# A change to a kernel

A Trainium2 kernel in Tile. Each change is traced through the code before it is run; then its result is given, and at the end why.

## The inputs

From the reference program:

~~~python
D_MODEL = 1024
BATCH = 1
SEQ = 256
DEPTH = 2
HEAD_DIM = 64
N_MOBA_HEADS = 8
N_FOX_HEADS = 8
N_ATTN_HEADS = N_MOBA_HEADS + N_FOX_HEADS
ATTN_WIDTH = N_ATTN_HEADS * HEAD_DIM
ROPE_DIMS = HEAD_DIM // 4
ROPE_THETA = 500000.0
MOBA_BLOCK = 256
MOBA_TOPK = 3
MOBA_QCHUNK = 64
FOX_QBLOCK = 128
FOX_BIAS_MEAN = 2.0
D_RNN = 1280
N_RNN_BLOCKS = 10
RNN_BLOCK_W = D_RNN // N_RNN_BLOCKS
CONV_WIDTH = 4
RG_C = 8.0
D_FF = 2816
N_EXPERTS = 8
TOP_K = 2
D_EXPERT = 3584
MOE_BLOCK = 256
N_EVEN_LAYERS = (DEPTH + 1) // 2
N_ODD_LAYERS = DEPTH // 2
NORM_EPS = 1e-6
kernel_name = "hybrid_moba_fox_rglru_moe"
~~~

The reference program's inputs, by name, type and shape:

~~~text
x: float32 [1, 256, 1024]
c: float32 [1, 1024]
w_ada: float32 [2, 1024, 6144]
b_ada: float32 [2, 6144]
norm_g: float32 [2, 4, 1024]
attn_w_in: float32 [1, 1024, 3080]
fox_b_f: float32 [1, 8]
attn_w_out: float32 [1, 1024, 1024]
ffn_w_gate: float32 [1, 1024, 2816]
ffn_w_up: float32 [1, 1024, 2816]
ffn_w_down: float32 [1, 2816, 1024]
lru_w_in: float32 [1, 1024, 2560]
lru_conv_w: float32 [1, 4, 1280]
lru_conv_b: float32 [1, 1280]
lru_w_a: float32 [1, 10, 128, 128]
lru_b_a: float32 [1, 1280]
lru_w_x: float32 [1, 10, 128, 128]
lru_b_x: float32 [1, 1280]
lru_lambda: float32 [1, 1280]
lru_w_out: float32 [1, 1280, 1024]
moe_w_router: float32 [1, 1024, 8]
moe_b_router: float32 [1, 8]
moe_w_gate: float32 [1, 8, 1024, 3584]
moe_w_up: float32 [1, 8, 1024, 3584]
moe_w_down: float32 [1, 8, 3584, 1024]
~~~

## The kernel

This version passes the check below. Parts that the changes do not touch are left out, as marked.

~~~python
from contextlib import ExitStack
import concourse.bass as bass
import concourse.tile as tile
from concourse.bass import ds
from concourse import mybir
from concourse._compat import with_exitstack
F32 = mybir.dt.float32
F32R = mybir.dt.float32r
BF16 = mybir.dt.bfloat16
U32 = mybir.dt.uint32
I32 = mybir.dt.int32
AF = mybir.ActivationFunctionType
# ... lines 13 to 15 left out
P = 128
D = 1024
S = 256
KT = 8
EPS = 1e-6
NEG = -1.0e30
N_RNN = 10
N_EXP = 8
N_CH = 7
SUB = 1024
WARM = [14, 4, 2]
# ... lines 27 to 34 stand in the diff
    ("lam", 10), ("router", 64), ("router_b", 8), ("wf", 64), ("bf", 1),
    ("ident", 128), ("mask", 256), ("utri", 128), ("iota", 128),
    ("iota8", 8), ("caps", 8), ("fold", 64),
]
SM = {}
_o = 0
for _n, _w in SM_SPEC:
    SM[_n] = (_o, _w)
    _o += _w
SM_COLS = _o
CAPS = [256, 128, 128, 64, 64, 64, 64]
def phases(chunks):
    out, prev = [], None
    for u, c in chunks:
        out += [(u, c, 0), (u, c, 1)]
        if prev:
            out.append((*prev, 2))
# ... lines 52 to 63 left out
def dense_plan():
    def ada(layer, s):
        return [("ada", layer, s, j) for j in range(KT)]
# ... lines 67 to 77 left out
    plan = []
    for i in range(4):
        plan += [("ada", 0, w, 2 * i + j) for w in (1, 0) for j in range(2)]
        plan += [("v", h, i) for h in range(2)]
# ... lines 82 to 86 left out
    plan += att[:8] + mix(att[8:16], late[:8]) + mix(att[16:], late[8:])
# ... lines 88 to 93 left out
    plan += mix(ffn, ada(1, 1) + ada(1, 0) + ada(1, 2) + ada(1, 4) + ada(1, 3))
    lru = []
    for n in range(10):
        if n in (2, 6):
            lru.append(("ax", n // 4))
        lru.append(("lu", n))
    lru += [("ax", 2)] + [("lg", n) for n in range(10)] + [("lo", n) for n in range(10)]
    a5 = ada(1, 5)
    plan += lru[:20] + a5[:2] + lru[20:24] + a5[2:4] + lru[24:28]
    plan += a5[4:6] + lru[28:30] + a5[6:] + lru[30:] + [("pad",)]
    assert len(plan) % 2 == 0
    return plan
@with_exitstack
def trunk_kernel(ctx, tc, xin, cbc, sm_d, at_d, wd, wm, out, stage=9):
    nc = tc.nc
    ctx.enter_context(tc.manual_schedule())
    V, A, T, G, SY = nc.vector, nc.scalar, nc.tensor, nc.gpsimd, nc.sync
    const = ctx.enter_context(tc.tile_pool(name="const", bufs=1))
    raws = ctx.enter_context(tc.tile_pool(name="raws", bufs=NRAW))
    hl = ctx.enter_context(tc.tile_pool(name="hl", bufs=1))
    tmp = ctx.enter_context(tc.tile_pool(name="tmp", bufs=2))
    ps = ctx.enter_context(tc.tile_pool(name="ps", bufs=1, space=PSUM))
    def bank(tag, bufs=1, dt=F32, shape=(P, 512)):
        return ps.tile(list(shape), dt, name=tag, tag=tag, bufs=bufs)
    def wbank():
        return bank("B", 4)
# ... lines 120 to 130 left out
    ident = C("ident")
    class Stream:
        def __init__(s, pages, kinds):
            s.pages, s.kinds = pages, kinds
            s.dma_at = 0
            s.at = 0
            s.raw = {}
            s.ready = []
            s.held = s.live = 0
            s.spare, s.cap, s.act = [], NHL0, True
            s.free, s.used = list(range(NHL)), []
        def load(s):
            while s.dma_at < len(s.pages):
                if s.live < NRAW:
                    make = None
                    tiles = [raws.tile([P, 2 * SUB], F32, name="raw")]
                    s.live += 1
                elif s.spare:
                    make = s.spare.pop(0)
                    tiles = make[0]()
                else:
                    return
# ... lines 153 to 162 stand in the diff
            make, subs = s.raw[s.at // 2]
            src = subs[s.at % 2]
            s.at += 1
            if s.at % 2 == 0:
                if make is None:
                    s.live -= 1
# ... lines 169 to 175 stand in the diff
                V.tensor_tensor_reduce(src, src, cond, 1.0, 0.0, op0=ALU.mult, op1=ALU.add,
                                       accum_out=modc[:, col:col + 1])
            elif kind[0] != "pad":
# ... lines 179 to 191 stand in the diff
            del s.used[:n]
        def fill(s, cap=None, ada=2):
            cap = s.cap if cap is None else cap
            s.load()
            while s.at < len(s.kinds):
                k = s.kinds[s.at][0]
                if k in ("ada", "pad"):
                    if ada <= 0:
                        break
                    ada -= 1
                elif len(s.ready) + s.held >= cap or not s.free:
# ... lines 203 to 205 left out
        def next(s, want=None):
            while not s.ready:
                s.step()
            hi, lo, kind = s.ready.pop(0)
            assert want is None or kind[0] == want, (kind, want)
            s.held += 1
            return hi, lo, kind
# ... lines 213 to 215 left out
    plan = dense_plan()
    n_dense = wd.shape[0]
    assert n_dense == len(plan) // 2
    pages = [lambda i=i: wd[i] for i in range(n_dense)]
    kinds = list(plan)
# ... lines 221 to 227 left out
    if stage >= 4:
        for u, c, w in MOE_PHASES:
            for h in range(2):
                i = c * 6 + w * 2 + h
                pages.append((lambda i=i: wm[0:1, i]) if u == 0 else ranked(u - 1, i))
                kinds += [("gud"[w],)] * 2
    ws = Stream(pages, kinds)
# ... lines 235 to 240 left out
    def pre_mod(layer, sc, sh, gi, ab=None, c=slice(0, 8)):
        a, b = ab or [const.tile([P, 8], F32, name=n, bufs=1) for n in ("modA", "modB")]
        m, bias = mods(layer, sc)
        V.scalar_tensor_tensor(a[:, c], m[:, c], 1.0, bias[:, c], op0=ALU.add, op1=ALU.add)
        V.tensor_tensor(a[:, c], a[:, c], norm_g(layer, gi)[:, c], op=ALU.mult)
        m, bias = mods(layer, sh)
        V.tensor_tensor(b[:, c], m[:, c], bias[:, c], op=ALU.add)
        return a, b
    rows = {}
    gcol = {}
    def gate_cols(layer, which, gi):
        g = gcol["g"] = tmp.tile([P, 8], F32, name="gcol", bufs=1)
        m, bias = mods(layer, which)
        V.tensor_tensor(g, m, bias, op=ALU.add)
        V.tensor_tensor(g, g, norm_g(layer, gi), op=ALU.mult)
    def gate_steps(pool, tag):
        g = gcol["g"]
        grow = rows["g"] = pool.tile([P, D], F32, name="grow", tag=tag, bufs=1)
        for h in range(2):
            b = wbank()
            for k in range(4):
                T.matmul(b[:, k * P:(k + 1) * P], g[:, h * 4 + k:h * 4 + k + 1].to_broadcast([P, P]),
                         ident, start=True, stop=True)
                yield
            A.activation(grow[:, h * 512:(h + 1) * 512], b, AF.Copy)
    def gate_rows():
        for _ in gate_steps(const, "grow"):
            pass
    def rstd(parts):
        v = tmp.tile([P, 1], F32, name="var", bufs=4)
        V.scalar_tensor_tensor(v, parts[:, 0:1], EPS, parts[:, 1:2], op0=ALU.add, op1=ALU.add)
# ... lines 272 to 274 left out
    def sumsq(src_halves):
        parts = tmp.tile([P, 2], F32, name="parts", bufs=4)
        for h in range(2):
            sq = tmp.tile([P, 512], BF16, name="sq", bufs=1)
            A.activation(sq, src_halves[h], AF.Square, scale=1.0 / 32, accum_out=parts[:, h:h + 1])
        return parts
    def new_xs():
        return const.tile([P, 2, D], F32, name="xs", tag="xs", bufs=1)
    def pre_norm(tt, xs):
        r = rstd(sumsq([x[:, tt, :512], x[:, tt, 512:]]))
        for h in range(2):
            c = slice(h * 512, (h + 1) * 512)
            V.tensor_scalar(xs[:, tt, c], x[:, tt, c], r, None, op0=ALU.mult)
        return r
    def post_norm(tt, y):
        r = rstd(sumsq(y))
        yg = tmp.tile([P, D], F32, name="yg", bufs=1)
        for h in range(2):
            V.tensor_tensor(yg[:, h * 512:(h + 1) * 512], y[h], rows["g"][:, h * 512:(h + 1) * 512],
                            op=ALU.mult)
        for h in range(2):
            c = slice(h * 512, (h + 1) * 512)
            V.scalar_tensor_tensor(x[:, tt, c], yg[:, c], r, x[:, tt, c], op0=ALU.mult, op1=ALU.add)
    def transposes(xs, tt, banks):
        for k in range(KT):
            T.transpose(banks[k // 2][:, (k % 2) * 256 + tt * P:(k % 2) * 256 + (tt + 1) * P],
                        xs[:, tt, k * P:(k + 1) * P], ident)
    def split(hi, lo, v32, act=False):
        if act:
            A.activation(hi, v32, AF.Copy)
        else:
            V.tensor_copy(hi, v32)
        V.tensor_tensor(lo, v32, hi.bitcast(F32), op=ALU.subtract)
    def new_hT():
        return [const.tile([P, KT, S], F32R, name=n, tag=n, bufs=1) for n in ("hThi", "hTlo")]
    def make_hT(banks, a, b, pool, hT, ks=range(KT), act=False):
        for k in ks:
            v32 = pool.tile([P, S], F32, name="v32", bufs=2)
            A.activation(v32, banks[k // 2][:, (k % 2) * 256:(k % 2) * 256 + 256], AF.Identity,
                         scale=a[:, k:k + 1], bias=b[:, k:k + 1])
            split(hT[0][:, k], hT[1][:, k], v32, act)
        return hT
    def mm3(o, lh, ll, rh, rl, start, stop):
        T.matmul(o, lh, rh, start=start, stop=False)
        T.matmul(o, lh, rl, start=False, stop=False)
        T.matmul(o, ll, rh, start=False, stop=stop)
    def wstat(o, w, hi, lo):
        wh, wl, _ = w
        for k in range(KT):
            c = slice(k * P, (k + 1) * P)
            mm3(o, wh[:, c], wl[:, c], hi[:, k], lo[:, k], k == 0, k == KT - 1)
    def y_banks():
        return [[bank("y0"), bank("y1")], [bank("t", 2), bank("t", 2)]]
    def down(Y, tt, yh, yl, w, start, stop):
        for h in range(2):
            c = slice(h * 512, (h + 1) * 512)
            mm3(Y[tt][h], yh, yl, w[0][:, c], w[1][:, c], start, stop)
    def warm(b, w, n):
        for _ in range(n):
            T.matmul(b, w[:, :P], w[:, :512], start=True, stop=True)
    def finish(Y, last, nxt):
        for tt in range(2):
            for h in range(2):
                c = slice(h * 512, (h + 1) * 512)
                for i, (w, yh, yl, st) in enumerate(last):
                    mm3(Y[tt][h], yh(tt), yl(tt), w[0][:, c], w[1][:, c], st, i == len(last) - 1)
        for tt in range(2):
            post_norm(tt, Y[tt])
        if not nxt:
            return None, None
        rs = []
        xs, banks = new_xs(), [wbank() for _ in range(4)]
        warm(banks[3], last[-1][0][0], WARM[0])
        for tt in range(2):
            rs.append(pre_norm(tt, xs))
            transposes(xs, tt, banks)
        return banks, rs
# ... lines 352 to 356 left out
    for j in range(2, 8):
        for kind in "qk":
            qk[kind, j] = [poolA.tile([P, S], F32R, name=f"{kind}{n}{j}") for n in ("hi", "lo")]
# ... lines 360 to 365 left out
    poolH = pb.enter_context(tc.tile_pool(name="poolH", bufs=1))
    at = poolH.tile([P, 640], F32, name="at")
    cosT, sinT, rot = at[:, 0:256], at[:, 256:512], at[:, 512:640]
# ... lines 369 to 372 left out
    A.activation(cond, cond, AF.Silu)
    xs = new_xs()
    banks = [wbank() for _ in range(4)]
    for tt in range(2):
# ... lines 377 to 379 left out
    hi, lo = hT
    vb = [[bank("y0"), bank("y1")], [bank("t", 2), bank("t", 2)]]
    for i in range(4):
        for _ in range(4):
            ws.step()
        kk = range(2 * i, 2 * i + 2)
        ab = pre_mod(0, 1, 0, 0, ab, slice(2 * i, 2 * i + 2))
# ... lines 387 to 389 left out
        for h in range(2):
            w = ws.next("v")
            for k in kk:
                c = slice((k % 2) * 512, (k % 2) * 512 + 512)
                for tt in range(2):
                    t = slice(tt * P, tt * P + P)
                    mm3(vb[h][tt], hi[:, k, t], lo[:, k, t], w[0][:, c], w[1][:, c], k == 0, k == 7)
        ws.release(2)
        if i == 2:
            ws.load()
            SY.dma_start(at, at_d)
    ws.fill(2)
    for h in range(2):
        c = slice(h * 512, h * 512 + 512)
        for tt in range(2):
            A.activation(vhi[:, tt, c], vb[h][tt], AF.Copy)
        for tt in range(2):
# ... lines 407 to 410 left out
    split(wf_hi, wf_lo, C("wf"))
    V.tensor_copy(id8, ident[:8, :8])
# ... lines 413 to 419 left out
        V.tensor_tensor(q32, t2, q32, op=ALU.add)
# ... lines 421 to 437 left out
        A.activation(e1, e1, AF.Exp, scale=-1.0)
        A.activation(za, za, AF.Exp, scale=-1.0)
        V.tensor_scalar(e2, e1, 1.0, None, op0=ALU.add)
        A.activation(za, za, AF.Ln, bias=1.0)
        A.activation(s8, e2, AF.Ln)
        yield
        V.scalar_tensor_tensor(z, z, 0.0, za, op0=ALU.min, op1=ALU.subtract)
        V.tensor_scalar(e2, e2, -1.0, None, op0=ALU.add)
        V.tensor_scalar(z, z, -8.0, None, op0=ALU.mult)
        V.tensor_scalar(msk, e2, 0.0, None, op0=ALU.is_equal)
        V.tensor_tensor_scan(za, ones8, z, 0.0, op0=ALU.mult, op1=ALU.add)
        V.tensor_tensor(e3, e2, msk, op=ALU.add)
# ... lines 450 to 452 left out
        V.tensor_tensor(s8, s8, e1, op=ALU.mult)
        V.tensor_tensor(s8, s8, e3, op=ALU.mult)
        V.tensor_tensor(e1, e1, msk, op=ALU.mult)
        V.tensor_tensor(s8, s8, e1, op=ALU.add)
        yield
        V.tensor_scalar(e2, lam, -1.0, 0.0, op0=ALU.mult, op1=ALU.max)
        V.tensor_tensor(s8, s8, e2, op=ALU.add)
        V.tensor_scalar(s4, s8, 4.0, None, op0=ALU.mult)
# ... lines 461 to 481 left out
        ws.done(ada=QA[i])
# ... lines 483 to 487 left out
    poolB = pb.enter_context(tc.tile_pool(name="poolB", bufs=1))
# ... lines 489 to 492 left out
    for i in range(2):
        ph, pl = pt4[:, 2 * i], pt4[:, 2 * i + 1]
# ... lines 495 to 497 left out
    def scores(p):
        (qh, ql), (kh, kl) = qk["q", p], qk["k", p]
        mx = poolB.tile([P, 4], F32, name="mx", bufs=2)
        res = []
# ... lines 502 to 521 left out
    def exps(res, mx):
        sums = poolB.tile([P, 4], F32, name="sums", bufs=2)
# ... lines 524 to 530 left out
    def norms(res, sums):
        for hh in range(2):
            for tt in range(2):
                c = slice(0, P) if tt == 0 else slice(P, 384)
                r = sums[:, hh * 2 + tt:hh * 2 + tt + 1]
                A.activation(res[hh][:, c], res[hh][:, c], AF.Copy, scale=r)
    def turn(p, res):
        for hh in range(2):
            pr = res[hh]
            b = wbank()
            T.transpose(b[:, 0:P], pr[:, P:2 * P], ident)
            T.transpose(b[:, P:2 * P], pr[:, 0:P], ident)
            T.transpose(b[:, 2 * P:3 * P], pr[:, 2 * P:3 * P], ident)
            ph, pl = pts[hh]
            A.activation(ph[:, :384], b[:, :384], AF.Copy)
            V.tensor_tensor(pl[:, :384], b[:, :384], ph[:, :384].bitcast(F32), op=ALU.subtract)
    def heads_out(p):
        b = wbank()
        c = slice(p * P, p * P + P)
        for hh in range(2):
            ph, pl = pts[hh]
            for kt in range(2):
                t = slice(kt * 256, kt * 256 + 256)
                mm3(b[:, hh * 256:hh * 256 + 256], vhi[:, kt, c], vlo[:, kt, c], ph[:, t], pl[:, t],
# ... lines 555 to 557 left out
        for hh in range(2):
            r = slice(hh * 64, hh * 64 + 64)
            src = b[r, hh * 256:hh * 256 + 256]
            A.activation(oh[r], src, AF.Copy)
        for hh in range(2):
            r = slice(hh * 64, hh * 64 + 64)
            src = b[r, hh * 256:hh * 256 + 256]
            V.tensor_tensor(ol[r], src, oh[r].bitcast(F32), op=ALU.subtract)
        return oh, ol
    Y = y_banks()
# ... lines 568 to 570 left out
    for p in range(10):
# ... lines 572 to 575 left out
        if p < 8:
            res, mx = scores(p)
        if 0 <= p - 1 < 8:
            turn(p - 1, probs.pop(p - 1))
        if p < 8:
            sums = exps(res, mx)
            ws.fill(0, QB[p])
            V.reciprocal(sums, sums)
        if 0 <= p - 2 < 7:
            w = ws.next("wo")
            oh, ol = outs.pop(p - 2)
# ... lines 587 to 590 left out
        if p < 8:
            norms(res, sums)
            probs[p] = res
        ws.done(int(0 <= p - 2 < 7), ada=QC[p])
    w = ws.next("wo")
    oh, ol = outs.pop(7)
    ma, mb = pre_mod(0, 4, 3, 2)
    banks, _ = finish(Y, [(w, o_of(oh), o_of(ol), False)], stage > 1)
# ... lines 599 to 605 left out
    poolH = pa.enter_context(tc.tile_pool(name="poolF", bufs=1))
    hi, lo = make_hT(banks, ma, mb, poolH, new_hT())
    ws.done(1)
    Y = y_banks()
    for c in range(6):
        n = 4 if c < 5 else 2
        bs = [wbank() for _ in range(n)]
        acts = []
        for j in range(n):
            w = ws.next("fg")
            wstat(bs[j][:, :S], w, hi, lo)
            ws.done()
        for j in range(n):
            w = ws.next("fu")
            wstat(bs[j][:, S:], w, hi, lo)
            sg = poolH.tile([P, S], F32, name="sg", bufs=2)
            A.activation(sg, bs[j][:, :S], AF.Silu)
# ... lines 623 to 626 left out
            split(ah, al, a32, True)
            acts.append((ah, al))
# ... lines 629 to 641 left out
        else:
            last = []
            for j in range(n):
                last.append((ws.next("fd"), part(acts[j][0]), part(acts[j][1]), False))
            ma, mb = pre_mod(1, 1, 0, 0)
            banks, _ = finish(Y, last, stage > 2)
# ... lines 648 to 652 left out
    def lend(make, last):
        ws.spare.append((make, len(plan) + 2 * last))
    def spare(tag, w=2 * SUB, pool=None, bufs=1):
        return (pool or poolM).tile([P, w], F32, name="raw", tag=tag, bufs=bufs)
    pa = ExitStack()
    poolR = pa.enter_context(tc.tile_pool(name="poolR", bufs=1))
# ... lines 659 to 661 left out
    hi, lo = make_hT(banks, ma, mb, poolR, new_hT())
    ws.done(len(last))
# ... lines 664 to 666 left out
    def conv_step(n, b):
        u = b[:, :S]
        cv = conv[:, n]
        A.activation(cv, u, AF.Identity, scale=cw[:, 30 + n:31 + n], bias=cb_[:, n:n + 1])
        for j in (2, 1, 0):
            sft = 3 - j
            V.scalar_tensor_tensor(cv[:, sft:], u[:, :S - sft], cw[:, j * 10 + n:j * 10 + n + 1], cv[:, sft:],
                                   op0=ALU.mult, op1=ALU.add)
    chl = {}
    def conv_split(n):
        ch = poolR.tile([P, S], F32R, name="ch", bufs=2)
        cl = poolR.tile([P, S], F32R, name="cl", bufs=2)
        split(ch, cl, conv[:, n], True)
        chl[n] = ch, cl
    def gates_mm(n):
        w = axw[n // 4]
        b = wbank()
        ch, cl = chl.pop(n)
        for g in range(2):
            c = slice((n % 4) * 256 + g * P, (n % 4) * 256 + g * P + P)
            mm3(b[:, g * S:(g + 1) * S], w[0][:, c], w[1][:, c], ch, cl, True, True)
        return b
    def gates_act(n, b):
        A.activation(rg[n // 5][:, n % 5], b[:, :S], AF.Sigmoid, bias=C("rb_a")[:, n:n + 1])
        ig = poolR.tile([P, S], F32, name="ig", bufs=2)
        A.activation(ig, b[:, S:], AF.Sigmoid, bias=C("rb_x")[:, n:n + 1])
# ... lines 693 to 696 left out
    def recur(g):
        r, a_, c = rg[g], aa[g], conv[:, 5 * g:5 * g + 5]
        A.activation(r, r, AF.Sqrt)
        V.scalar_tensor_tensor(r, a_, 1.0, r, op0=ALU.add, op1=ALU.mult)
        V.tensor_tensor(r, r, c, op=ALU.mult)
        V.memset(a_[:, :, 0:1], 0.0)
        V.tensor_tensor_scan(*[t.rearrange("p n s -> p (n s)") for t in (c, a_, r)], 0.0,
                             op0=ALU.mult, op1=ALU.add)
    def gated(a, z):
# ... lines 706 to 709 left out
        split(*[t[:, a - 5 * g:z - 5 * g] for t in ys[g]], conv[:, a:z], True)
    def exp_tanh(f, dst, scale, g):
        for i in range(5):
            n = 5 * g + i
            A.activation(dst[g][:, i], rg[g][:, i], f, scale=scale[:, n:n + 1])
    def gelu(n):
        A.activation(ge[:, n:n + 2], gbk.pop(n).rearrange("p (a b) -> p a b", a=2), AF.Gelu_apprx_tanh)
# ... lines 717 to 727 left out
    for n in range(2 * N_RNN):
        if n in (2, 6, N_RNN):
            axw.append(ws.next("ax"))
        if n < N_RNN:
            w = ws.next("lu")
            b = wbank()
            wstat(b[:, :S], w, hi, lo)
        else:
            m = n - N_RNN
            w = ws.next("lg")
            if m % 2 == 0:
                b = gbk[m] = wbank()
            wstat(b[:, (m % 2) * S:(m % 2 + 1) * S], w, hi, lo)
# ... lines 741 to 745 left out
            conv_step(n, b)
        if 2 <= n < N_RNN + 2:
            gates_act(n - 2, gb)
        if n < N_RNN:
            ws.done()
        else:
            for f in beside.get(m, []):
                f()
            ws.act = m not in ONV
            ws.done(ada=4)
    ws.act = True
# ... lines 757 to 764 stand in the diff
    for n in range(N_RNN):
        w = ws.next("lo")
        yh, yl = [t[:, n % 5] for t in ys[n // 5]]
        def part(t):
            return lambda tt: t[:, tt * P:(tt + 1) * P]
        if n < 8:
            for tt in range(2):
                down(Y, tt, part(yh)(tt), part(yl)(tt), w, n == 0, False)
            if n == 4:
                gate_rows()
            ws.done()
        else:
            last.append((w, part(yh), part(yl), False))
    ma, mb = pre_mod(1, 4, 3, 2)
    lb = bank("y0")
    rsb = {}
    def router(tt, banks):
        t = slice(tt * P, (tt + 1) * P)
        if not tt:
            rsb["h"] = poolR.tile([P, KT, S], F32, name="h32", tag="ge")
        for k in range(KT):
            o = rsb["h"][:, k, t]
            src = banks[k // 2][:, (k % 2) * 256 + tt * P:(k % 2) * 256 + (tt + 1) * P]
            if (k > 5, k % 2)[tt]:
                V.tensor_scalar(o, src, ma[:, k:k + 1], mb[:, k:k + 1], op0=ALU.mult, op1=ALU.add)
            else:
                A.activation(o, src, AF.Identity, scale=ma[:, k:k + 1], bias=mb[:, k:k + 1])
        for k in range(KT):
            T.matmul(lb[:8, 256 + tt * P:256 + (tt + 1) * P], C("router")[:, k * 8:k * 8 + 8],
                     rsb["h"][:, k, t], start=k == 0, stop=k == KT - 1)
    banks, rx = finish(Y, last, stage > 3)
    if stage > 3:
        for tt in range(2):
            router(tt, banks)
    if stage == 3:
        store()
        pa.close()
        pd.close()
        return
    pa.close()
    pd.close()
    pa = ExitStack()
    poolM = pa.enter_context(tc.tile_pool(name="poolM", bufs=1))
    xsp = [poolM.tile([P, 2, D], F32R, name=n, tag=n) for n in ("xhi", "xlo")]
# ... lines 809 to 816 stand in the diff
    iota, iota8 = C("iota"), C("iota8")
    lT = poolM.tile([8, S], F32, name="lT", tag="PT", bufs=4)
    A.activation(lT, lb[:8, 256:], AF.Copy)
    for tt in range(2):
        T.matmul(lb[:, tt * 8:tt * 8 + 8], lT[:, tt * P:(tt + 1) * P], ident[:8, :8], start=True, stop=True)
    def tokens_lo(tt):
        V.scalar_tensor_tensor(xsp[1][:, tt], x[:, tt], rx[tt], xsp[0][:, tt].bitcast(F32),
                               op0=ALU.mult, op1=ALU.subtract)
    for tt in range(2):
        A.activation(xsp[0][:, tt], x[:, tt], AF.Copy, scale=rx[tt])
# ... lines 827 to 838 left out
    V.tensor_tensor(lg, lb[:, :16].rearrange("p (t e) -> p t e", t=2),
                    C("router_b").unsqueeze(1).to_broadcast([P, 2, 8]), op=ALU.add)
    for tt in range(2):
        V.max(m8[:, tt], lg[:, tt])
    for tt in range(2):
# ... lines 844 to 846 left out
    for t, e in ((oh0, 0), (wt, 1)):
        V.tensor_tensor(t, i8, ixf[:, :, e:e + 1].to_broadcast([P, 2, 8]), op=ALU.is_equal)
    V.tensor_tensor(sel, oh0, wt, op=ALU.add)
    tokens_lo(0)
    warm(bank("y1"), last[-1][0][0], WARM[1])
    rb = wbank()
    T.matmul(rb[:, 0:8], utri, sel[:, 0], start=True, stop=True)
    T.matmul(rb[:, 8:16], ones, sel[:, 0], start=True, stop=False)
    T.matmul(rb[:, 8:16], utri, sel[:, 1], start=False, stop=True)
    T.matmul(rb[:, 16:24], ones, sel[:, 0], start=True, stop=False)
    T.matmul(rb[:, 16:24], ones, sel[:, 1], start=False, stop=True)
    warm(bank("y1"), last[-1][0][0], WARM[2])
    V.scalar_tensor_tensor(p1, rb[:, 0:16].rearrange("p (t e) -> p t e", t=2), 1.0, sel,
# ... lines 860 to 866 stand in the diff
        for col, n, base in items:
            offs.append(o)
            V.scalar_tensor_tensor(pp[:, :, o:o + n], iota[:, :n].unsqueeze(1).to_broadcast([P, 2, n]),
                                   float(base), col(slice(0, 2)).to_broadcast([P, 2, n]), op0=ALU.add,
                                   op1=ALU.is_equal)
            o += n
        assert o == 256
        res = []
        for i in cols:
            if items[i][1] == 64:
                if len(res) % 2 == 0:
                    xc2 = const.tile([P, 2, KT, P], F32R, name="xTc", tag="hTlo" if res else "hThi", bufs=1)
# ... lines 879 to 886 stand in the diff
        for k in range(KT):
            if k % 2 == 0:
                b = new_bank()
            c = slice(k * P, (k + 1) * P)
            ob = b[:, (k % 2) * 256:(k % 2) * 256 + 256]
            for tt in range(2):
                T.matmul(ob, xsp[0][:, tt, c], pp[:, tt], start=tt == 0, stop=False)
                T.matmul(ob, xsp[1][:, tt, c], pp[:, tt], start=False, stop=tt == 1)
            if k % 2 == 0:
                continue
            first = offs[cols[0]]
            n = offs[cols[-1]] + items[cols[-1]][1] - first
            v = poolM.tile([P, 2 * S], F32, name="vg", tag="v32", bufs=1)
            v = v.rearrange("p (a q s) -> p a q s", q=2, s=n)[:, (k // 2) % (256 // n)]
            for q in range(2):
                j = k - 1 + q
                A.activation(v[:, q], b[:, q * 256 + first:q * 256 + first + n], AF.Identity,
                             scale=ma[:, j:j + 1], bias=mb[:, j:j + 1])
            kk = slice(k - 1, k + 1)
            for r, i in zip(res, cols):
                o = offs[i] - first
                split(r[0][:, kk], r[1][:, kk], v[:, :, o:o + items[i][1]], True)
            yield
            yield
        for r, u in zip(res, units):
            u.x.append(r)
    def mm2(o, both, rh, rl, start, stop):
        if not stop:
            T.matmul(o, both, rh, start=start, stop=False)
        T.matmul(o[:64], both[:, :64], rl, start=False, stop=False)
        if stop:
            T.matmul(o, both, rh, start=False, stop=True)
    hc2 = []
    def packed_hT():
        if not hc2:
            t = const.tile([P, 2, 4, P], F32R, name="hTc", tag="grow", bufs=1)
            hc2.extend([t[:, 0], t[:, 1]])
        hc2.append(hc2.pop(0))
        return hc2[0]
    class Unit:
        def __init__(s, rank, weight, kind, base=0):
# ... lines 928 to 934 stand in the diff
                for tt in range(2):
                    o, src = m[:, tt], iota
# ... lines 937 to 944 stand in the diff
                for tt in range(2):
                    T.transpose(b[:, tt * P:(tt + 1) * P], m[:, tt], ident)
                pt = poolM.tile([P, S], F32, name="PT", bufs=4)
                A.activation(pt, b[:, :S], AF.Copy)
                s.pt.append(pt)
                yield
        def proj(s, ws_, banks_, kind, beside):
            for i in range(4):
                w = ws_.next(kind)
                for t in range(s.tiles):
                    b = banks_[t]
                    xh, xl, xc = s.x[t]
                    for kk in range(2):
                        k = 2 * i + kk
                        c = slice(kk * 512, kk * 512 + 512)
                        if s.packed:
                            mm2(b, xc[:, k], w[0][:, c], w[1][:, c], k == 0, k == KT - 1)
                        else:
                            mm3(b, xh[:, k], xl[:, k], w[0][:, c], w[1][:, c], k == 0, k == KT - 1)
                beside(i)
                ws_.done()
        def act_gate(s, gb):
            res = []
            for t in range(s.tiles):
                g = poolM.tile([P, 512], F32, name="sg", bufs=2)
                A.activation(g, gb[t], AF.Copy if s.packed else AF.Silu)
                res.append(g)
            return res
        def act_up(s, g, ub):
            if s.packed:
                u = poolM.tile([P, 512], F32, name="sg", bufs=2)
                A.activation(u, ub[0], AF.Copy)
                return [g[0], u]
            for t in range(s.tiles):
                V.tensor_tensor(g[t], g[t], ub[t], op=ALU.mult)
            return g
        def turn(s, a):
            if s.packed:
                b = bank("t", 2)
                for q in range(2):
                    for j in range(4):
                        T.matmul(b[:, q * 256 + j * 64:q * 256 + j * 64 + 64], a[q][:, j * P:(j + 1) * P],
                                 C("fold"), start=True, stop=True)
                v = poolM.tile([P, 2, S], F32, name="v32", bufs=1)[:, 0]
                A.activation(v, b[:, :256], AF.Silu)
                V.tensor_tensor(v, v, b[:, 256:], op=ALU.mult)
                yield None
                hc = packed_hT()
                v3 = v.rearrange("p (j s) -> p j s", j=4)
                split(hc[:, :, :64], hc[:, :, 64:], v3, True)
                yield [hc]
            res = []
            for t in range(s.tiles):
                b = bank("t", 2)
                for j in range(4):
                    T.transpose(b[:, j * P:(j + 1) * P], a[t][:, j * P:(j + 1) * P], ident)
                hh = poolM.tile([P, 512], F32R, name="hTh", bufs=2)
                hlo = poolM.tile([P, 512], F32R, name="hTl", bufs=2)
                A.activation(hh, b, AF.Copy)
                V.tensor_tensor(hlo, b, hh.bitcast(F32), op=ALU.subtract)
                res.append((hh, hlo))
            yield res
        def down(s, ws_, hT, c, beside, end):
            def piece(yb, w, t, j, first, last):
                for h in range(2):
                    q = slice(h * 512, h * 512 + 512)
                    if s.packed:
                        mm2(yb[h], hT[0][:, j], w[0][:, q], w[1][:, q], first, last)
                    else:
                        hh, hlo = hT[t]
                        sl = slice(j * P, (j + 1) * P)
                        mm3(yb[h], hh[:, sl], hlo[:, sl], w[0][:, q], w[1][:, q], first, last)
            if not s.wide:
                if c == 0:
                    s.yb = [bank("y0"), bank("y1")]
# ... lines 1020 to 1029 left out
            yb = [[wbank(), wbank()] for t in range(2)]
            for i in (0, 2):
                ww = [ws_.next("d") for _ in range(2)]
                for t in range(2):
# ... lines 1034 to 1040 left out
                    for h in range(2):
                        q = slice(h * 512, h * 512 + 512)
                        if c == 0:
                            V.tensor_copy(s.ya[:, t, q], yb[t][h])
                        else:
                            V.tensor_tensor(s.ya[:, t, q], s.ya[:, t, q], yb[t][h], op=ALU.add)
# ... lines 1047 to 1049 left out
    class Moe:
        def __init__(s, stream, first):
            s.ws, s.first, s.late, s.tasks = stream, first, [], []
            s.gate, s.turns, s.hT = {}, [], {}
        def tick(s):
            for q in (s.late, s.tasks):
                while q:
# ... lines 1057 to 1059 left out
                    except StopIteration:
                        q.pop(0)
        def drain(s, q):
            while q:
                for _ in q.pop(0):
                    pass
        def phase(s, u, c, w, ph_last=False):
            def beside(i):
# ... lines 1068 to 1073 left out
                if i == 3 and w == 1:
                    s.turns.append([u, c, False, u.turn(u.act_up(s.gate.pop(u), ub))])
            if w == 2 and (u, c) not in s.hT:
                s.finish_turn(u, c)
            if w == 0:
                if c == 0 and len(u.x) < u.tiles:
                    s.drain(s.tasks)
                s.gate[u] = [wbank() for _ in range(u.tiles)]
                u.proj(s.ws, s.gate[u], "g", beside)
            elif w == 1:
                ub = [wbank() for _ in range(u.tiles)]
                u.proj(s.ws, ub, "u", beside)
            else:
                s.down(u, c, s.hT.pop((u, c)), beside)
# ... lines 1088 to 1097 left out
        def down(s, u, c, hT, beside):
            if c == 0 and not u.wide:
                s.drain(s.late)
            def end():
                if c == N_CH - 1:
                    if len(u.pt) < u.tiles:
                        s.drain(s.tasks)
                    s.drain(s.late)
                    s.late.append(s.scatter(u))
                    s.tick()
            u.down(s.ws, hT, c, beside, end)
        def scatter(s, u):
            if u.wide:
                y = [u.ya[:, t] for t in range(2)]
            else:
                y = tmp.tile([P, D], F32, name="ysb", tag="yg", bufs=1)
                for h in range(2):
                    A.activation(y[:, h * 512:(h + 1) * 512], u.yb[h], AF.Copy)
                y = [y]
            for _ in range(3):
                yield
            if s.first:
                total["acc"] = const.tile([P, 2, D], F32, name="acc", tag="xs", bufs=1)
            acc = total["acc"]
# ... lines 1122 to 1132 stand in the diff
                                               op0=ALU.mult, op1=ALU.add)
                    yield h == 1
            s.first = False
        def finish(s, close):
            s.drain(s.tasks)
            for ready in s.late.pop(0):
                if ready:
                    next(close)
            s.drain([close])
    unit0 = Unit(column(p1, 0), column(wt, 0), "B")
    prep = gather([(column(p1, 0), P, 0), (column(p1, 1), P, 0)], [0], [unit0], wbank)
    next(prep)
    tokens_lo(1)
    ws.done(len(last))
    for _ in prep:
        pass
# ... lines 1149 to 1160 left out
    def ranks():
        V.tensor_tensor(g2[:, :, 1:2], m8[:, :, 1:2], m8[:, :, 0:1], op=ALU.subtract)
        A.activation(g2[:, :, 1:2], g2[:, :, 1:2], AF.Exp)
        V.tensor_scalar(g2[:, :, 0:1], g2[:, :, 1:2], 1.0, None, op0=ALU.add)
        V.reciprocal(g2[:, :, 0:1], g2[:, :, 0:1])
        V.tensor_tensor(g2[:, :, 1:2], g2[:, :, 1:2], g2[:, :, 0:1], op=ALU.mult)
        for tt in range(2):
            V.tensor_scalar(wt[:, tt], wt[:, tt], g2[:, tt, 1:2], None, op0=ALU.mult)
            V.scalar_tensor_tensor(wt[:, tt], oh0[:, tt], g2[:, tt, 0:1], wt[:, tt], op0=ALU.mult, op1=ALU.add)
        yield
# ... lines 1171 to 1175 left out
        yield
# ... lines 1177 to 1179 left out
        yield
        V.tensor_tensor(srt, srt, C("caps"), op=ALU.subtract)
        V.tensor_reduce(over, srt, axis=AX.X, op=ALU.max)
        V.tensor_scalar(over, over, 0.0, None, op0=ALU.max)
        V.tensor_copy(overi, over)
        yield
        V.tensor_tensor(ohr, iota8.unsqueeze(1).to_broadcast([P, 7, 8]),
                        permf[:, 0:7].unsqueeze(2).to_broadcast([P, 7, 8]), op=ALU.is_equal)
        prod = poolM.tile([P, 512], F32, name="sg", bufs=2)[:, :112]
        prod = prod.rearrange("p (t r e) -> p t r e", t=2, r=7)
        for src, dst in ((p1, pr), (wt, wtr)):
            V.tensor_tensor(prod, src.unsqueeze(2).to_broadcast([P, 2, 7, 8]),
                            ohr.unsqueeze(1).to_broadcast([P, 2, 7, 8]), op=ALU.mult)
            V.tensor_reduce(dst, prod, axis=AX.X, op=ALU.add)
            yield
    total = {}
    moe = Moe(ws, True)
    units = [unit0] + [Unit(column(pr, r), column(wtr, r), "ABBCCCC"[r]) for r in range(7)]
    def quad():
        return [(column(pr, r), 64, 0) for r in range(3, 7)]
# ... lines 1200 to 1212 stand in the diff
        (1, 1, 0): [units[1].maps()],
# ... lines 1214 to 1242 stand in the diff
        tt8 = poolM.tile([P, 8], F32, name="tt8")
        V.tensor_scalar(capv, iota8, 0.0, float(P), op0=ALU.is_equal, op1=ALU.mult)
        for r in range(7):
            V.tensor_scalar(tt8, ohr[:, r], float(CAPS[r]), None, op0=ALU.mult)
            V.tensor_tensor(capv, capv, tt8, op=ALU.add)
        for tt in range(2):
            V.tensor_tensor(p1[:, tt], p1[:, tt], capv, op=ALU.subtract)
        V.memset(ctr, 0.0)
        ro = poolM.tile([P, 2, 2], F32, name="ro")
        zero = poolM.tile([P, 2, 1], F32, name="zero")
        V.memset(zero, 0.0)
        xsp[:] = [poolM.tile([P, 2, D], F32R, name=n, tag=n) for n in ("xhi", "xlo")]
        for tt in range(2):
            r = rstd(sumsq([x[:, tt, :512], x[:, tt, 512:]]))
            for h in range(2):
                q = slice(h * 512, (h + 1) * 512)
                z = poolM.tile([P, 512], F32, name="sg", bufs=2)
                V.tensor_scalar(z, x[:, tt, q], r, None, op0=ALU.mult)
                split(xsp[0][:, tt, q], xsp[1][:, tt, q], z, True)
        with tc.For_i(0, N_EXP) as e:
            V.tensor_scalar(tt8, iota8, ctr, None, op0=ALU.is_equal)
            V.tensor_scalar(ctr, ctr, 1.0, None, op0=ALU.add)
            for tt in range(2):
                for q, src in ((0, p1), (1, wt)):
                    V.tensor_tensor_reduce(jk, src[:, tt], tt8, 1.0, 0.0, op0=ALU.mult, op1=ALU.add,
                                           accum_out=ro[:, tt, q:q + 1])
            un = Unit(column(ro, 0), column(ro, 1), "B")
            for _ in gather([(un.rank, P, 0), (column(zero, 0), P, 0)], [0], [un]):
                pass
            for _ in un.maps():
                pass
            pg, kd = [], []
            order = phases([(0, c) for c in range(N_CH)])
            for u, c, w in order:
                for h in range(2):
                    pg.append(lambda c=c, w=w, h=h: wm[ds(e, 1), c * 6 + w * 2 + h])
                    kd += [("gud"[w],)] * 2
            m = Moe(Stream(pg, kd), False)
# ... lines 1281 to 1287 stand in the diff
    ada = i["w_ada"]
    win, wo = i["attn_w_in"][0], i["attn_w_out"][0]
    fg, fu, fd = i["ffn_w_gate"][0], i["ffn_w_up"][0], i["ffn_w_down"][0]
    lin, lout = i["lru_w_in"][0], i["lru_w_out"][0]
    ax = np.zeros((12, 2, P, P), lin.dtype)
    ax[:10, 0] = i["lru_w_a"][0]
    ax[:10, 1] = i["lru_w_x"][0]
    ax = ax.reshape(3, 8, P, P).transpose(0, 2, 1, 3).reshape(3, P, SUB)
    def ks(w, j):
        return w[:, j * P:(j + 1) * P].reshape(KT, P, P).transpose(1, 0, 2).reshape(P, SUB)
    def rows(w, j):
        return w[j * P:(j + 1) * P]
    def piece(kind):
        k = kind[0]
        if k == "ada":
            _, layer, s, j = kind
            c = s * D + j * P
            return ada[layer][:, c:c + P].T
        if k == "v":
            _, h, q = kind
            w = win[q * 256:(q + 1) * 256, 2048 + h * 512:2048 + (h + 1) * 512]
            return w.reshape(2, P, 512).transpose(1, 0, 2).reshape(P, SUB)
# ... lines 1310 to 1313 left out
        if k == "wo":
            return rows(wo, kind[1])
# ... lines 1316 to 1319 left out
        if k == "fd":
            return rows(fd, kind[1])
# ... lines 1322 to 1325 left out
        if k == "lo":
            return rows(lout, kind[1])
        if k == "ax":
            return ax[kind[1]]
        return np.zeros((P, SUB), lin.dtype)
    plan = dense_plan()
    out = np.empty((len(plan) // 2, P, 2, SUB), lin.dtype)
    for n, kind in enumerate(plan):
        out[n // 2, :, n % 2] = piece(kind)
    return out.reshape(len(plan) // 2, P, 2 * SUB)
def layout(i):
    import numpy as np
    f = np.float32
    def cols(a):
        a = np.asarray(a)
        return a.reshape(-1, P).T
# ... lines 1342 to 1345 left out
    put("ada_b", cols(i["b_ada"]))
    put("norm_g", cols(i["norm_g"]))
    put("conv_w", cols(i["lru_conv_w"]))
    put("conv_b", cols(i["lru_conv_b"]))
    put("rb_a", cols(i["lru_b_a"]))
    put("rb_x", cols(i["lru_b_x"]))
    put("lam", cols(i["lru_lambda"]))
    put("router", i["moe_w_router"][0].reshape(KT, P, 8).transpose(1, 0, 2).reshape(P, 64))
    put("router_b", np.broadcast_to(i["moe_b_router"].reshape(1, 8), (P, 8)))
    put("wf", i["attn_w_in"][0][:, 3072:].reshape(KT, P, 8).transpose(1, 0, 2).reshape(P, 64))
    put("bf", i["fox_b_f"].reshape(8, 1))
    ar = np.arange(P)
    put("ident", np.eye(P, dtype=f))
# ... lines 1359 to 1365 left out
    at = np.zeros((P, 640), f)
# ... lines 1367 to 1370 left out
    at[:, 0:256] = 1.0
    for hh in range(2):
        for d in range(half):
            for o, sg in ((0, -1.0), (half, 1.0)):
                r = hh * 64 + o + d
                at[r, 0:256] = cos[:, d]
                at[r, 256:512] = sin[:, d]
                src = hh * 64 + (half - o) + d
                at[src, 512 + r] = sg
# ... lines 1380 to 1382 left out
    wm = np.empty((8, N_CH, 3, 2, P, 2, SUB), f)
    for n, w in enumerate((mg, mu)):
        t = w.transpose(0, 4, 1, 3, 2, 5).reshape(8, N_CH, 2, 2, P, SUB)
        wm[:, :, n] = t.transpose(0, 1, 2, 4, 3, 5)
    wm[:, :, 2] = md.transpose(0, 1, 2, 4, 3, 5)
    wm = wm.reshape(8, N_CH * 6, P, 2 * SUB)
    return {
        "x": np.ascontiguousarray(i["x"][0]),
        "c": np.ascontiguousarray(np.broadcast_to(i["c"].reshape(1, D), (P, D))),
        "sm": sm, "at": at, "wd": dense_pieces(i), "wm": wm,
    }
_INS = ["x", "c", "sm", "at", "wd", "wm"]
def kernel(**inputs):
    import numpy as np
    import concourse.bacc as bacc
    from concourse.bass_utils import run_bass_kernel_spmd
    laid = layout({k: np.asarray(v) for k, v in inputs.items()})
    nc = bacc.Bacc("TRN2", target_bir_lowering=False, num_devices=1)
    arrays, args = {}, []
    for name in _INS:
        a = laid[name]
        arrays[f"in_{name}_dram"] = a
        args.append(nc.dram_tensor(f"in_{name}_dram", a.shape, mybir.dt.from_np(a.dtype),
                                   kind="ExternalInput").ap())
    args.append(nc.dram_tensor("out_0_dram", (S, D), F32, kind="ExternalOutput").ap())
# ... lines 1408 to 1411 left out
~~~

## The check

Each version is built for the chip and then run in the instruction-level simulator with its race detector on. The run must end, and the outputs must be finite and agree with the reference within bounds. A version can fail by a data race, a semaphore race, a deadlock, NaN or inf, wrong values, a read of memory that it has not written, or a refusal by the build. The simulator fills memory that was never written with NaN and refuses most reads of bytes that still belong to an earlier tile. Tile gives a tile its slot at its first write; tiles of one tag take their slots in the order in which the code first writes them, while other ready work may be reordered; a deadlock over slots is found when the kernel is built.

## Change 1, to the kernel above

~~~diff
--- before.py
+++ after.py
@@ -27,8 +27,9 @@
 NRAW = 5
 NHL = 8
 NHL0 = 6
-L1 = []
-L2 = [20]*2
+LENT = 30
+PRE = (7, 5, 2)
+LENT0 = 12
 ONV = (2, 4, 6)
 SM_SPEC = [
     ("ada_b", 96), ("norm_g", 64), ("conv_w", 40), ("conv_b", 10), ("rb_a", 10), ("rb_x", 10),
@@ -153,10 +154,13 @@
                 src = s.pages[s.dma_at]()
                 src = src if len(src.shape) == 2 else src.rearrange("a p c -> p (a c)")
                 w = 2 * SUB // len(tiles)
+                subs = [t[:, o:o + SUB] for t in tiles for o in range(0, w, SUB)]
+                s.dma_at += 1
+                if s.dma_at == len(s.pages):
+                    tiles, w = subs, SUB
                 for i, t in enumerate(tiles):
                     SY.dma_start(t, src[:, i * w:(i + 1) * w])
-                s.raw[s.dma_at] = make, [t[:, o:o + SUB] for t in tiles for o in range(0, w, SUB)]
-                s.dma_at += 1
+                s.raw[s.dma_at - 1] = make, subs
         def step(s):
             s.load()
             kind = s.kinds[s.at]
@@ -169,7 +173,7 @@
                 elif s.at < make[1]:
                     s.spare.append(make)
                 elif len(make) > 2:
-                    s.free.append(make[2])
+                    make[3].append(make[2])
             if kind[0] == "ada":
                 _, layer, which, j = kind
                 col = layer * 48 + which * 8 + j
@@ -179,13 +183,16 @@
                 i = s.free.pop(0)
                 s.used.append(i)
                 hi, lo = s.pair(i, F32R, ("whi", "wlo"))
-                split(hi, lo, src, s.act)
+                n = 2 if s.at == len(s.kinds) else 1
+                for i in range(0, SUB, SUB // n):
+                    q = slice(i, i + SUB // n)
+                    split(hi[:, q], lo[:, q], src[:, q], s.act)
                 s.ready.append((hi, lo, kind))
         def pair(s, i, dt=F32, names=("raw", "raw")):
             return [hl.tile([P, SUB], dt, name=n, tag=f"{t}{i}") for n, t in zip(names, ("whi", "wlo"))]
-        def lend_pair(s, last):
+        def lend_pair(s, last, then=None):
             i = s.free.pop()
-            s.spare.append((lambda: s.pair(i), last, i))
+            s.spare.append((lambda: s.pair(i), last, i, s.free if then is None else then))
         def release(s, n):
             s.held -= n
             s.free += s.used[:n]
@@ -757,8 +764,9 @@
     if stage > 3:
         lend(lambda: [spare("hThi", pool=const)], 90)
         lend(lambda: [spare("hTlo", pool=const)], 90)
-        for n in L1:
-            ws.lend_pair(len(plan) + 2 * n)
+        ws.cap = 5
+        for _ in range(2):
+            ws.lend_pair(len(plan) + 2 * LENT)
     gated(8, 10)
     Y = y_banks()
     last = []
@@ -809,8 +817,8 @@
     lend(lambda: [spare(t, SUB, bufs=2) for t in ("xTh", "xTl")], 12)
     lend(lambda: [spare("grow", SUB, const), spare("half", SUB)], 100)
     lend(lambda: [spare("xs", 2 * SUB, const)], 20)
-    for n in L2:
-        ws.lend_pair(len(plan) + 2 * n)
+    place = []
+    ws.lend_pair(len(plan) + 2 * LENT0, place)
     ws.load()
     p1 = poolM.tile([P, 2, 8], F32, name="p1")
     wt = poolM.tile([P, 2, 8], F32, name="wt")
@@ -860,7 +868,7 @@
                            op0=ALU.add, op1=ALU.mult)
     def column(t, e):
         return lambda tt: t[:, tt, e:e + 1]
-    def gather(items, cols, units, new_bank=lambda: bank("t", 2)):
+    def gather(items, cols, units, new_bank=lambda: bank("t", 2), taken={}):
         pp = poolM.tile([P, 2, 256], F32R, name="pp", tag="pp", bufs=1)
         o = 0
         offs = []
@@ -879,8 +887,11 @@
                 xc = xc2[:, len(res) % 2]
                 res.append((xc[:, :, 0:64], xc[:, :, 64:128], xc))
             else:
-                xh = poolM.tile([P, KT, P], F32R, name="xTh", bufs=2)
-                xl = poolM.tile([P, KT, P], F32R, name="xTl", bufs=2)
+                if i in taken:
+                    xh, xl = [t.rearrange("p (k s) -> p k s", k=KT) for t in taken[i]]
+                else:
+                    xh = poolM.tile([P, KT, P], F32R, name="xTh", bufs=2)
+                    xl = poolM.tile([P, KT, P], F32R, name="xTl", bufs=2)
                 res.append((xh, xl, None))
         for i in range(3):
             yield
@@ -928,7 +939,7 @@
             s.rank, s.weight, s.kind, s.base = rank, weight, kind, base
             s.wide, s.packed = kind == "A", kind == "C"
             s.tiles = 2 if s.wide else 1
-            s.pt, s.x = [], []
+            s.pt, s.x, s.sums = [], [], None
         def maps(s):
             for i in range(s.tiles):
                 m = poolM.tile([P, 2, S], F32, name="map", tag="v32", bufs=1)[:, :, :P]
@@ -937,8 +948,11 @@
                     if s.packed:
                         o = o.rearrange("p (a b) -> p a b", a=2)
                         src = iota[:, :64].unsqueeze(1).to_broadcast([P, 2, 64])
-                    V.tensor_scalar(o, src, float(s.base + i * P), s.rank(tt), op0=ALU.add,
-                                    op1=ALU.is_equal)
+                    if s.sums:
+                        V.tensor_scalar(o, src, s.rank(tt), s.weight(tt), op0=ALU.is_equal, op1=ALU.mult)
+                    else:
+                        V.tensor_scalar(o, src, float(s.base + i * P), s.rank(tt), op0=ALU.add,
+                                        op1=ALU.is_equal)
                 for _ in range(4):
                     yield
                 b = bank("t", 2)
@@ -1122,11 +1136,13 @@
             for tt in range(2):
                 for h in range(2):
                     q = slice(h * 512, h * 512 + 512)
-                    b = bank("t", 2)
+                    b = u.sums[tt][h] if u.sums else bank("t", 2)
                     for t in range(u.tiles):
-                        T.matmul(b, u.pt[t][:, tt * P:(tt + 1) * P], y[t][:, q], start=t == 0,
+                        T.matmul(b, u.pt[t][:, tt * P:(tt + 1) * P], y[t][:, q], start=t == 0 and not u.sums,
                                  stop=t == u.tiles - 1)
-                    if s.first:
+                    if u.sums:
+                        pass
+                    elif s.first:
                         V.tensor_scalar(acc[:, tt, q], b, u.weight(tt), None, op0=ALU.mult)
                     else:
                         V.scalar_tensor_tensor(acc[:, tt, q], b, u.weight(tt), acc[:, tt, q],
@@ -1200,13 +1216,14 @@
     def lend_lo():
         lend(lambda: [spare("xlo")], len(pages))
         yield
+    def gather_pair():
+        yield from gather(pair, [0, 1], units[2:4], taken={1: ws.pair(place[0], F32R, ("xTh", "xTl"))})
     pair = [(column(pr, r), P, 0) for r in (1, 2)]
     both = [(column(pr, 0), P, b) for b in (0, P)]
     plan = {
         (0, 1, 0): [ranks(), unit0.maps()],
-        (0, 4, 0): [gather(pair, [0], units[2:3])],
+        (0, 4, 0): [gather_pair()],
         (2, 2, 0): [units[2].maps()],
-        (2, 4, 0): [gather(pair, [1], units[3:4])],
         (3, 2, 0): [units[3].maps()],
         (3, 4, 0): [gather(quad(), [0, 1, 2, 3], units[4:8])],
         (3, 5, 2): [gather(both, [0, 1], [units[1]] * 2), lend_lo()],
@@ -1214,29 +1231,43 @@
     }
     for r in range(4, 8):
         plan[r, 2, 0] = [units[r].maps()]
+    def preload():
+        for tt in range(2):
+            for h, q in enumerate(cols):
+                b = units[7].sums[tt][h] = wbank()
+                T.matmul(b, ident, total["acc"][:, tt, q], start=True, stop=False)
+                yield
+    cols = [slice(0, 512), slice(512, 1024)]
+    units[7].sums = [[None] * 2 for _ in range(2)]
+    plan[PRE] = [preload()]
     for ph in MOE_PHASES:
         if ph == (7, 3, 0):
             gate_cols(1, 5, 3)
             moe.tasks.append(gate_steps(const, "hThi"))
             flag = nc.values_load(overi[0:1, 0:1], min_val=0, max_val=S)
+        if ph == (4, 0, 0):
+            ws.free.append(place.pop())
         moe.tasks += plan.get(ph, [])
         ws.cap = 4 if ph in MOE_PHASES[-3:-1] else NHL
         moe.phase(units[ph[0]], *ph[1:], ph == MOE_PHASES[-2])
     res = const.tile([P, 2, D], F32, name="res", tag="hTlo")
-    cols = [slice(0, 512), slice(512, 1024)]
-    def closing():
-        rs, acc = [], total["acc"]
+    def closing(y):
+        rs = []
         for tt in range(2):
-            parts = sumsq([acc[:, tt, q] for q in cols])
-            for q in cols:
-                V.tensor_tensor(res[:, tt, q], acc[:, tt, q], rows["g"][:, q], op=ALU.mult)
+            parts = sumsq(y[tt])
+            for h, q in enumerate(cols):
+                V.tensor_tensor(res[:, tt, q], y[tt][h], rows["g"][:, q], op=ALU.mult)
             rs.append(rstd(parts))
             yield
         for tt in range(2):
             for q in cols:
                 V.scalar_tensor_tensor(res[:, tt, q], res[:, tt, q], rs[tt], x[:, tt, q], op0=ALU.mult, op1=ALU.add)
                 SY.dma_start(out[tt * P:(tt + 1) * P, q], res[:, tt, q])
-    moe.finish(closing())
+    acc = total["acc"]
+    moe.finish(closing(units[7].sums))
+    for tt in range(2):
+        for h, q in enumerate(cols):
+            A.activation(acc[:, tt, q], units[7].sums[tt][h], AF.Copy)
     with tc.If(flag > 0):
         capv = poolM.tile([P, 8], F32, name="capv")
         ctr = poolM.tile([P, 1], F32, name="ctr")
@@ -1281,7 +1312,7 @@
             for ph in order:
                 m.phase(un, *ph[1:])
             m.drain(m.late)
-        moe.drain([closing()])
+        moe.drain([closing([[acc[:, tt, q] for q in cols] for tt in range(2)])])
     pa.close()
 def dense_pieces(i):
     import numpy as np
~~~

### Trace

1. Hunks in order.
   - Constants: `LENT=30`, `PRE=(7,5,2)`, `LENT0=12` replace `L1`, `L2`.
   - `load`: the last page goes in two DMAs of SUB columns.
   - `step`: a lent pair returns to `make[3]`; the last piece is split in two halves.
   - `lend_pair`: gains a target list.
   - Before the `lo` loop: `ws.cap = 5`, two pairs of tags whi/wlo lent.
   - At MoE start: one pair lent, with target `place`.
   - `gather`: `taken` supplies xh, xl.
   - `Unit.sums`: `maps` folds in the weight; `scatter` accumulates into banks of tag B.
   - Units 2 and 3 are gathered together at (0,4,0); the index returns at (4,0,0).
   - `preload` copies acc into four B banks; `closing(y)` reads them; acc is rewritten before the If.

2. Last page. `subs` is two [P,1024] views of one raw tile, or the two lent tiles. With `tiles, w = subs, SUB`, the DMAs take `src[:, 0:1024]` and `src[:, 1024:2048]`. Earlier pages keep w=2048 or 1024. `s.raw[s.dma_at - 1]` is the old key after the increment. In the If's stream the source is rearranged to two dims before slicing. Bytes and keys agree.

3. Last split. `s.at` is already incremented, so n=2 only on the last kind: columns 0:512 and 512:1024. `i` is reused after `s.used.append(i)` and `s.pair(i,...)`, so the shadowing is harmless.

4. Does `s.free.pop()` ever meet an empty list? Before the first lends `NHL0=6` caps held+ready, leaving at least 2 of 8. Two pops leave 6 slots. With cap 5, `done` after `lo` 7 leaves at most 5 taken; taking `lo` 8 and 9 moves two from ready to held, still 5, so 8-2-5=1 remains for `place`. Later 5 slots serve the stream, and `proj` holds one at a time. `ws.done(len(last))` returns two before unit 0 starts. No empty pop follows.

5. Is `place` filled when `place[0]` is read? Count MoE pages from 0. At MoE start, `lo` 8, 9 plus three g pieces give at=plan+3, so page 1 is half consumed. In flight: 5 raws, hThi, hTlo, 2 pairs = 9, pages 1 to 9. The new lends take page 10 (xTh/xTl), 11 (grow/half), 12 (xs), 13 (`place`). Page 13 ends at kind 28, and 28 >= 24 sends the index to `place`. The `phases` pattern puts (0,4,0) after 11 phases, kind 44. The list holds one index by then.

6. The spare xTh tile: page 10 ends at 22 < 24, so it is lent again to about page 23, whose splits are kinds 46 and 47. Would unit 2's first xTh write be traced before these, closing a slot cycle? At (0,4,0) the stream has 8-3=5 slots, so `fill` runs to about 44+5=49; `gather` also yields three times before its first matmul. The two splits are already traced and the slot can be released. Unit 0 keeps the other slot, as with the earlier gather of unit 2. This is the tightest timing in the change, and it closes by about one piece plus several ticks.

7. Pair gather: cols [0,1], offs 0 and 128, first=0, n=256. `vg` [P,512] as (a q s) with s=256 gives a=1 and index 0; v is [P,2,256]. Splits read 0:128 into unit 2 and 128:256 into unit 3. The taken tiles are [P,1024] F32R viewed [P,8,128]. Their previous `raw` tile was read by kinds 26 and 27. That tag is not in `free` until `ws.free.append(place.pop())` at (4,0,0), while unit 3's last x reads are in (3,6,1), traced earlier if unit 4 follows unit 3; the printed keys suggest it, the line of MOE_PHASES is left out.

8. LENT pairs return once consumed at kind 60 or later, so from then the depth is 5+2+1=8, as in the old version after its lends ended. hThi lent to 180 can reach about page 96, kind 194, before the quad gather near 212. The longer early depth does not reach it.

9. Banks. B has four slots and `preload` takes all four. The order from `phases` ends (7,6,0), (7,6,1), (7,5,2), (7,6,2). The last gate and up banks are read in `act_up`, called inside `beside(3)` of (7,6,1), before `preload` is queued. The remaining phases are downs on y0, y1 and turns on t. The gate_steps task was queued at (7,3,0), ahead of it. No later `wbank()` outside the If competes.

10. Is acc complete at preload? Unit 6's scatter is drained at (7,0,2) at the latest, by `if c == 0 and not u.wide: s.drain(s.late)`, so its writes are traced first and the dependency is tracked.

11. Are all four `sums` entries set before scatter uses them? The tick at the end of the last down runs only the ysb copies, because three yields precede the loop. `finish` begins with `s.drain(s.tasks)`, which would finish `preload` if any of it were left. The closing generator holds the outer list and indexes it later.

12. Accumulation: each bank gets `start=True, stop=False` with ident, covering all 128 partitions and 512 columns, then one matmul with start=`True and not sums`=False, stop=True. The Trainium skill's PSUM page says a matmul without first_mm adds where the bit is set, and another bank's first_mm leaves this bank alone. The seed goes through TensorE, not an engine write, so it is kept.

13. Values: the map is (iota == rank)*weight, [P,1] fp32 scalars, base 0 for unit 7 and one tile. Transposed, row slot and column token carry weight[token]; both packed 64-row halves carry it, as before. `sums` is set before `maps` runs at (7,2,0). The result equals acc + weight·y.

14. `closing`: ready is yielded at h==1, so tt=0 is read after both its banks are stopped. ScalarE Square and VectorE multiply each read one PSUM tensor, which is legal, and Tile orders same-bank access. The ScalarE copies refill acc before the If, whose loop adds to acc and whose last closing reads acc slices. Sources are written on both paths.

15. Forecast: no failure was reached. The riskiest new access is unit 2's xTh write after the longer lending, closed by prefilling to about kind 49; next is the four-bank preload, closed by the phase order and `s.drain(s.tasks)`. Residual doubt lies in the unseen tick and MOE_PHASES lines. A pass is expected.

Verdict before the run: it passes the check (chance of passing: 83 in 100).

### Result

The version passed the check.

## Why change 1 passed

A near version deadlocked:

~~~text
DeadlockException: Deadlock detected!
Tile B_14419 (needed by I-14332, BassTileLoopBlock from kernel.py::1293) is waiting for a slot of tag 'B' (without tag= or offset=, a tile's tag is its name) of pool 'ps' (bufs=4); all of that tag's slots are held by B_14161, B_14183, B_14195, B_14205.
If the tiles on a line above must be live at the same time, raise bufs= for their tag or give some of them another tag.
  line 1439, in kernel: with tile.TileContext(nc) as tc:
~~~

From that version to this one:

~~~diff
--- before.py
+++ after.py
@@ -1266,8 +1266,8 @@
     acc = total["acc"]
     moe.finish(closing(units[7].sums))
+    for tt in range(2):
+        for h, q in enumerate(cols):
+            A.activation(acc[:, tt, q], units[7].sums[tt][h], AF.Copy)
     with tc.If(flag > 0):
-        for tt in range(2):
-            for h, q in enumerate(cols):
-                A.activation(acc[:, tt, q], units[7].sums[tt][h], AF.Copy)
         capv = poolM.tile([P, 8], F32, name="capv")
         ctr = poolM.tile([P, 1], F32, name="ctr")
~~~

The new code fills all four slots of tag `"B"` of pool `ps`: `preload` stores `units[7].sums[tt][h] = wbank()` four times, and `closing` still reads them after the last phase. The code inside `tc.If(flag > 0)` needs the same tag again, since `Moe.phase` in the `tc.For_i(0, N_EXP)` body allocates its gate and up banks with `wbank()`.

What keeps it right is the place of `A.activation(acc[:, tt, q], units[7].sums[tt][h], AF.Copy)`. It stands before the `If`, so the last read of each bank is outside, all four slots can be released first, and the conditional code takes the sums only from `acc` in SBUF.

The near version differs only by having those copies as the first statements inside the `If`. Its build stopped with `B_14419`, needed by the `BassTileLoopBlock` `I-14332`, waiting on tag `'B'` (bufs=4), all held by `B_14161`, `B_14183`, `B_14195`, `B_14205`. These are likely the four sums; the message gives no source line for them. Although the copies precede the loop in the text, the slots were not free for it. The slot rule comes from the message. That the `If` block itself delays the release is likely, not stated by it.

On a chip. No chip run of this version is shown, and a pass in the simulator leaves that open.

The trace in hindsight. The forecast was right, but no step asked whether the four sums are released before the conditional code. Step 9 came nearest: it counted `preload` taking all four B banks, then limited itself to "No later `wbank()` outside the If competes", leaving aside the `wbank()` calls inside. Step 14 placed the copies before the `If` and used that only for the contents of `acc`.

One step is false. Step 9, "The last gate and up banks are read in `act_up`": `act_up` reads `ub`; the gate bank is read by `act_gate`.

Steps 7, 8, 11 and 15 lean on left-out `MOE_PHASES` or tick lines. The pass settles for the build and simulator the xTh timing of step 6 and the four-bank preload of step 9.

To carry over. When a change keeps every slot of a PSUM tag live up to a conditional block whose body allocates from that tag, check that the last read of those tiles stands before the block; a read at the top of the block left a nested loop without a slot here.
